# A change to a kernel

A Trainium2 kernel in raw Bass. Each change is traced through the code before it is run; then its result is given, and at the end why.

## The inputs

From the reference program:

~~~python
D_MODEL = 1024
BATCH = 1
SEQ = 512
DEPTH = 1
MEM_TOKENS = 256
D_FF = 2816
NORM_EPS = 1e-6
GDN_HEADS = 4
GDN_HEAD_DIM = 128
GDN_WIDTH = GDN_HEADS * GDN_HEAD_DIM
GDN_CONV = 4
GDN_CHUNK = 64
MOBA_HEADS = 4
MOBA_HEAD_DIM = 64
MOBA_WIDTH = MOBA_HEADS * MOBA_HEAD_DIM
MOBA_BLOCK = 256
MOBA_TOPK = 3
MOBA_Q_BLOCK = 128
MEM_HEADS = 4
MEM_HEAD_DIM = 64
MEM_WIDTH = MEM_HEADS * MEM_HEAD_DIM
D_MIX = GDN_WIDTH + MOBA_WIDTH + MEM_WIDTH
IN_SPLITS = (GDN_WIDTH, GDN_WIDTH, GDN_WIDTH, GDN_WIDTH, GDN_HEADS, GDN_HEADS,
             MOBA_WIDTH, MOBA_WIDTH, MOBA_WIDTH, MEM_WIDTH)
kernel_name = "hymba_gdn_moba_macaron_layer"
_drawn_inputs = setup_inputs
def setup_inputs(seed: int = 0) -> dict:
    key = jax.random.key(seed)
    ks = jax.random.split(key, 24)
    f32 = jnp.float32
    L = DEPTH
    d_in = sum(IN_SPLITS)
    def dense(k, fan_in, fan_out):
        return jax.random.normal(k, (L, fan_in, fan_out), f32) * fan_in ** -0.5
    def gain(k, n):
        return 1.0 + 0.02 * jax.random.normal(k, (L, n), f32)
    dt = jnp.exp(jax.random.uniform(ks[8], (L, GDN_HEADS), f32, math.log(1e-3), math.log(1e-1)))
    return {
        "x": jax.random.normal(ks[0], (BATCH, SEQ, D_MODEL), f32),
        "mem": jax.random.normal(ks[1], (BATCH, MEM_TOKENS, D_MODEL), f32),
        "ffn1_norm": gain(ks[2], D_MODEL),
        "ffn1_w_gate": dense(ks[3], D_MODEL, D_FF),
        "ffn1_w_up": dense(ks[4], D_MODEL, D_FF),
        "ffn1_w_down": dense(ks[5], D_FF, D_MODEL),
        "mix_norm": gain(ks[6], D_MODEL),
        "w_in": dense(ks[7], D_MODEL, d_in),
        "gdn_conv_w": jax.random.normal(ks[9], (L, GDN_CONV, 3 * GDN_WIDTH), f32) * GDN_CONV ** -0.5,
        "gdn_a_log": jnp.log(jax.random.uniform(ks[10], (L, GDN_HEADS), f32, 1.0, 16.0)),
        "gdn_dt_bias": dt + jnp.log(-jnp.expm1(-dt)),
        "gdn_out_norm": gain(ks[11], GDN_HEAD_DIM),
        "moba_q_norm": gain(ks[12], MOBA_HEAD_DIM),
        "moba_k_norm": gain(ks[13], MOBA_HEAD_DIM),
        "mem_norm": gain(ks[14], D_MODEL),
        "w_mem_kv": dense(ks[15], D_MODEL, 2 * MEM_WIDTH),
        "mem_q_norm": gain(ks[16], MEM_HEAD_DIM),
        "mem_k_norm": gain(ks[17], MEM_HEAD_DIM),
        "w_out": dense(ks[18], D_MIX, D_MODEL),
        "ffn2_norm": gain(ks[19], D_MODEL),
        "ffn2_w_gate": dense(ks[20], D_MODEL, D_FF),
        "ffn2_w_up": dense(ks[21], D_MODEL, D_FF),
        "ffn2_w_down": dense(ks[22], D_FF, D_MODEL),
    }
def setup_inputs(seed=0):
    import zlib
    import numpy as np
    out = dict(_drawn_inputs(seed))
    spreads = {}
    factors = {'ffn1_norm': 5.773,
     'mix_norm': 4.022,
     'gdn_out_norm': 20.352,
     'moba_q_norm': 196.241,
     'moba_k_norm': 144.86,
     'mem_norm': 32.981,
     'mem_q_norm': 27.458,
     'mem_k_norm': 33.616,
     'ffn2_norm': 34.517}
    for name, (base, spread) in spreads.items():
        noise = np.random.default_rng([zlib.crc32(name.encode()), seed]).standard_normal(out[name].shape)
        drawn = base * np.exp(spread * noise) if base else spread * noise
        out[name] = __import__('jax').numpy.asarray(drawn.astype(out[name].dtype))
    for name, factor in factors.items():
        out[name] = (out[name] * factor).astype(out[name].dtype)
    return out
~~~

## The kernel

This version passes the check below. Parts that the changes do not touch are left out, as marked.

~~~python
from contextlib import ExitStack
import concourse.bass as bass
from concourse import mybir
F32 = mybir.dt.float32
F32R = mybir.dt.float32r
ALU = mybir.AluOpType
ACT = mybir.ActivationFunctionType
AX = mybir.AxisListType
P = 128
T = 512
NC_ = T // P
D = 1024
KD = D // P
M = 256
MC = M // P
FG = 2816 // 256
H = 4
# ... lines 18 to 21 left out
SLOPES = [2.0 ** (-8.0 * (h + 1) / H) for h in range(H)]
# ... lines 23 to 33 left out
C_ID, C_UP, C_ONE, C_NEG, C_LEV = 0, P, 2 * P, 3 * P, 4 * P
# ... lines 35 to 45 left out
def build(nc, stream, x_in, mem_in, ab_in, small_in, const_in, out):
    with ExitStack() as ctx:
# ... lines 48 to 70 left out
        rtm, _, _ = place("rtm", [P, 3, NC_])
        rmem, _, _ = place("rmem", [P, 2, MC])
        msq_, _, _ = place("stat_mean", [P, 48])
        root, _, _ = place("stat_root", [P, 48])
        newt, _, _ = place("stat_newton", [P, 48])
        inv0, _, _ = place("stat_inv", [P, 48])
        rqk, _, _ = place("rqk", [P, 8, NC_])
# ... lines 78 to 80 left out
        gates, _, _ = place("gates", [P, 16, 16])
# ... lines 82 to 92 left out
        mv, _, _ = place("mv", [P, NC_, M])
        ck, _, _ = place("ck", [P, 2, M])
        cv, _, _ = place("cv", [P, MC, M])
# ... lines 96 to 115 left out
        mem_prob = [place(f"mem_prob{i}", [P, M], at=(spare if i < 2 else xt_at + two + one) + i % 2 * M * 4)[0]
# ... lines 117 to 128 left out
        memx, _, nxt = place("memx", [P, KD, M], at=kt_at)
        memhi, _, nxt = place("memhi", [P, KD, M], F32R, at=nxt)
        memlo, _, nxt = place("memlo", [P, KD, M], F32R, at=nxt)
        memsq, _, _ = place("memsq", [P, KD, M], at=cq_at)
        warm, _, _ = place("warm", [P, T], F32R, at=mid)
        msum, _, nxt2 = place("msum", [P, M], at=nxt2)
        mksq, _, nxt2 = place("mksq", [P, 2, M], at=nxt2)
        ck_rows, _, _ = place("ck_rows", [P, MC, M], at=spare)
        assert nxt2 <= z_at
        ahi2, _, _ = place("ahi2", [P, KD, T], F32R, at=kt_at)
        alo2, _, _ = place("alo2", [P, KD, T], F32R, at=z_at)
        sqx2, _, nxt2 = place("sqx2", [P, KD, T], at=mid + 2 * T * 4)
        sum2_hi, sum2_lo, ones_r = (place(f"sum2_{i}", [P, T], F32R, at=nxt2 - (KD - i) * T * 4)[0] for i in (1, 2, 7))
        x_hi, x_lo, x_sq = (ahi, ahi, ahi2), (alo, alo, alo2), (sqx, sqx, sqx2)
        assert nxt <= top
        psum = [ctx.enter_context(nc.psum_tensor(f"bank{i}", [P, T], F32)) for i in range(8)]
        ident, upper = cst[:, C_ID:C_ID + P], cst[:, C_UP:C_UP + P]
        ones, negmask = cst[:, C_ONE:C_ONE + P], cst[:, C_NEG:C_NEG + P]
        headsel = cst[:, C_SEL:C_SEL + 2]
        def level(l):
            return cst[:, C_LEV + l * DH:C_LEV + (l + 1) * DH]
        def over_heads(ap):
            return ap.unsqueeze(1).broadcast_to([P, H, DH])
        def heads(bank):
            return psum[bank][:, :].rearrange("p (h t) -> p h t", h=H)
        def pairs_of(bank):
            return psum[bank][:, :].rearrange("p (j h t) -> p j h t", j=2, h=H)
        half = (slice(0, DH), slice(DH, P))
        def turned(q, r):
            return slice(P * q + DH * r, P * q + DH * r + DH)
        def product(q, r):
            return slice(M + P * r + DH * q, M + P * r + DH * q + DH)
        def y_out(j, q):
            return slice(P * j + DH * q, P * j + DH * q + DH)
        def s_out(j, q):
            return slice(M + P * j + DH * q, M + P * j + DH * q + DH)
        def step(bank):
            return psum[bank][:, M:T].rearrange("p (j q t) -> p j q t", j=2, q=2)
        def col(c):
            return small[:, c:c + 1]
# ... lines 169 to 175 stand in the diff
            return gates[:, n, :].rearrange("p (h c) -> p h c", h=H)
        def gcol(n, h, c):
            return gates[:, n, h * NC_ + c:h * NC_ + c + 1]
        cst_in, masks_in, small_sem, ab_sem, out_done = (
            sem(n) for n in ("cst_in", "masks_in", "small_sem", "ab_sem", "out_done"))
        mem_sems = [sem(f"mem_in{i}") for i in range(2)]
        w0_in = [sem(f"w0_in{i}") for i in range(NP - 1)]
        half_in = [sem(f"half_in{i}") for i in range(3)]
        warm_ready = sem("warm_ready")
        piece_hi, piece_lo = sem("piece_hi"), sem("piece_lo")
        gain_ready, cv_raw = sem("gain_ready"), sem("cv_raw")
        x_sem = [sem(f"x_in{i}") for i in range(NP)]
        raw_in = [sem(f"raw_in{i}") for i in range(RAW)]
        w_hi, w_lo, w_used = sem("w_hi"), sem("w_lo"), sem("w_used")
        cv_ready = sem("cv_ready")
        dve_chain = sem("dve_chain")
        ab_hi, ab_lo = sem("ab_hi"), sem("ab_lo")
        mem_hi, mem_lo, mem_sq, mem_sum, mem_stat = (
            sem(n) for n in ("mem_hi", "mem_lo", "mem_sq", "mem_sum", "mem_stat"))
        ck_ps, rm_ready = sem("ck_ps"), sem("rm_ready")
        ck_raw, ck_sq, rmk_ready, ckbc_ps, ck_ready = (
            sem(n) for n in ("ck_raw", "ck_sq", "rmk_ready", "ckbc_ps", "ck_ready"))
        mean_ready, root_ready = sem("mean_ready"), sem("root_ready")
        a_hi, a_lo, sq_ready, stat_done = sem("a_hi"), sem("a_lo"), sem("sq_ready"), sem("stat_done")
        rtm_ready, rbc_ps, r_ready = sem("rtm_ready"), sem("rbc_ps"), sem("r_ready")
        gate_done, gate_scaled, silu_done, up_done = (
            sem(n) for n in ("gate_done", "gate_scaled", "silu_done", "up_done"))
        silu_scaled, h_done, h_hi, h_lo = sem("silu_scaled"), sem("h_done"), sem("h_hi"), sem("h_lo")
        down_done, x_added = sem("down_done"), sem("x_added")
        p_done, p_evac, conv_done, qkv_ready = sem("p_done"), sem("p_evac"), sem("conv_done"), sem("qkv_ready")
        sqk_ready, z_ready = sem("sqk_ready"), sem("z_ready")
        qk_rows, qk_row_sb, qk_turned, qk_read = (
            sem(n) for n in ("qk_rows", "qk_row_sb", "qk_turned", "qk_read"))
        sqa_ready, sqa_used = sem("sqa_ready"), sem("sqa_used")
        att_summed, att_row_sb = sem("att_summed"), sem("att_row_sb")
        g_dve, g_act, g_pe = sem("g_dve"), sem("g_act"), sem("g_pe")
        gates_ready, rqk_ready, ratt_ready = sem("gates_ready"), sem("rqk_ready"), sem("ratt_ready")
# ... lines 213 to 290 left out
        def _(pool):
# ... lines 292 to 294 left out
            def split(u, count):
                pool.wait_ge(w_hi, count + 1)
                nc.gpsimd.tensor_tensor(wlo[:, u % RING, :], raw[:, u % RAW, :],
                                        whi[:, u % RING, :].bitcast(F32), ALU.subtract).then_inc(w_lo, 1)
# ... lines 299 to 341 left out
        def _(act):
            A = nc.scalar
            def weight_hi(u, count=None, loads=None):
# ... lines 345 to 349 left out
                A.activation(whi[:, u % RING, :], raw[:, u % RAW, :], ACT.Copy).then_inc(w_hi, 1)
            def sqrt(n, width, c0=0):
                act.wait_ge(mean_ready, n + 1)
                A.activation(root[:, c0:c0 + width], msq_[:, c0:c0 + width], ACT.Sqrt).then_inc(root_ready, 1)
# ... lines 354 to 360 left out
            def part_hi(u, c0, c1, landed, count, done):
                act.wait_ge(landed, count)
                A.activation(whi[:, u % RING, c0:c1], raw[:, u % RAW, c0:c1], ACT.Copy).then_inc(done, 1)
            def x_high(stage, gain, d):
                A.activation(x_hi[stage][:, d, :], x[:, d, :], ACT.Copy, scale=col(gain + d)).then_inc(a_hi, 1)
# ... lines 366 to 380 left out
            A.activation(gain_qk[:, 0:1], col(S_MQ), ACT.Copy, scale=col(S_MK)).then_inc(gain_ready, 1)
            A.activation(gain_qk[:, 1:2], col(S_CQ), ACT.Copy, scale=col(S_CK)).then_inc(gain_ready, 1)
            for d in range(KD):
                x_square(0, d)
            for i in range(2):
                act.wait_ge(mem_sems[i], 16)
                for k in range(4 * i, 4 * i + 4):
                    A.activation(memhi[:, k, :], memx[:, k, :], ACT.Copy, scale=col(S_GMEM + k)).then_inc(mem_hi, 1)
# ... lines 389 to 395 left out
            A.activation(abhi[:], abr[:], ACT.Copy).then_inc(ab_hi, 1)
            sqrt(0, NC_)
            weight_hi(4)
            act.wait_ge(ck_ps, 2)
            for c in range(MC):
                A.activation(ck_rows[:, c, :], psum[4 + c][:, 0:M], ACT.Copy).then_inc(ck_raw, 1)
                A.activation(mksq[:, c, :], psum[4 + c][:, 0:M], ACT.Square).then_inc(ck_sq, 1)
            def ffn_last(f, units):
# ... lines 404 to 409 left out
                for a in range(2):
                    act.wait_ge(h_done, 2 * i + (n0 + a + 1))
                    A.activation(hhi[:, a, :], gbuf[:, a, :], ACT.Copy).then_inc(h_hi, 1)
                for u in units:
                    weight_hi(u)
            def ffn_pair(f, j):
                n0, u0 = 2 * FG * f, U_FFN[f]
                for b in range(2):
# ... lines 418 to 424 left out
                    for a in range(2):
                        act.wait_ge(h_done, 4 * j + (n0 + 2 * b + a + 1))
                        A.activation(hhi[:, 2 * b + a, :], gbuf[:, a, :], ACT.Copy).then_inc(h_hi, 1)
# ... lines 428 to 433 left out
            def qk_square(q):
                act.wait_ge(qkv_ready, q + 1)
# ... lines 436 to 438 left out
            def qk_row_copy(g):
                act.wait_ge(qk_rows, g + 1)
                A.activation(sqk[:, 0, :], psum[6][:], ACT.Copy).then_inc(qk_row_sb, 1)
            x_parts(1, S_GM, lambda d: act.wait_ge(x_added, KD * (FG - 1) + d + 1))
            for n in range(6):
                weight_hi(U_IN + n + 2)
                if n == 0:
                    sqrt(1, NC_)
                    sqrt(2, MC)
                    sqrt(3, 4 * MC)
                for q in (2 * n, 2 * n + 1):
                    act.wait_ge(conv_done, q + 1)
                    A.activation(qkv[:, q, :], psum[CONV_BANKS[q % 2]][:], ACT.Silu).then_inc(qkv_ready, 1)
# ... lines 452 to 466 left out
            def att_row_copy():
                act.wait_ge(att_summed, 1)
                A.activation(sqa[:, 2, :], psum[7][:], ACT.Copy).then_inc(att_row_sb, 1)
# ... lines 470 to 474 left out
            def prep_keys(c):
                act.wait_ge(prep_ps[3], c + 1)
                for h in range(H):
                    A.activation(kt[:, c, h, :], heads(PREP_BANKS[c][1])[:, h, :], ACT.Copy,
                                 scale=gcol(G_ET, h, c)).then_inc(kt_ready, 1)
            def prep_values(c):
                act.wait_ge(prep_ps[4], c + 1)
                for h in range(H):
                    A.activation(qkv[:, 8 + h, c * P:(c + 1) * P], heads(PREP_BANKS[c][2])[:, h, :],
                                 ACT.Copy, scale=gcol(G_IRK, h, c)).then_inc(bv_ready, 1)
            def level_copy(pair, l):
                act.wait_ge(y_ps, n_y(pair, l) + 1)
                if l < LAST:
                    for e in range(2):
                        A.activation(ty[pair][:, :, M + P * e:M + P * (e + 1)],
                                     psum[Y_BANKS[e]][:, 0:M].rearrange("p (j t) -> p j t", j=2),
                                     ACT.Copy).then_inc(y_sb, 1)
                    A.activation(ty[pair][:, :, 0:M], psum[T_BANK][:, :].rearrange("p (j t) -> p j t", j=2),
                                 ACT.Copy).then_inc(y_sb, 1)
                else:
                    y = ty[pair][half[1], :, :].rearrange("p j t -> p (j t)")[:, 0:T]
                    A.activation(y, psum[Y_BANKS[0]][half[1], :], ACT.Copy).then_inc(y_sb, 1)
                    for r in reversed(half):
                        A.activation(xt[r, 2 * pair:2 * pair + 2, :, r], pairs_of(T_BANK)[r, :, :, :],
                                     ACT.Copy).then_inc(y_sb, 1)
            def mem_weights(p, e):
# ... lines 501 to 505 left out
                A.activation(mem_prob[a % 4][:, :], psum[SCORE_BANKS[e]][:, 0:M], ACT.Exp,
                             bias=negmax[:, a % 4:a % 4 + 1], scale=ratt[:, 4 + t, c, e:e + 1],
                             accum_out=rowsum[:, a % 4:a % 4 + 1]).then_inc(exp_done, 1)
            def mem_copy(p):
                act.wait_ge(pt_ps, p + 1)
                A.activation(mem_ptr[:], psum[TURN_BANKS[0]][:, :].rearrange("p (e b t) -> p e b t", e=2, b=MC),
                             ACT.Copy).then_inc(pt_sb, 1)
            def weights(p, e):
# ... lines 514 to 518 left out
                A.activation(prob[a % 4][:, 0:w], prob[a % 4][:, 0:w], ACT.Exp, bias=negmax[:, a % 4:a % 4 + 1],
                             scale=SLOPES[2 * t + e], accum_out=rowsum[:, a % 4:a % 4 + 1]).then_inc(exp_done, 1)
            def copy_both(p):
                n = p // 2 + 1
                act.wait_ge(pt_ps, n_turn(p) + 1)
                A.activation(ptr[p % 2][:, :, 0:n, :], psum[TURN_BANKS[0]][:, 0:2 * n * P].rearrange(
                    "p (e b t) -> p e b t", e=2, b=n), ACT.Copy).then_inc(pt_sb, 1)
            def copy(p, e):
                n = p // 2 + 1
                act.wait_ge(pt_ps, n_turn(p) + e + 1)
                A.activation(ptr[p % 2][:, e, 0:n, :], heads(TURN_BANKS[e])[:, 0:n, :], ACT.Copy).then_inc(pt_sb, 1)
            def result(p):
                c, t = divmod(p, 2)
                act.wait_ge(pv_done, NM + p + 1)
                A.activation(ahi[:, 4 + t, c * P:(c + 1) * P], psum[TURN_BANKS[0]][:, 0:P], ACT.Copy).then_inc(yb_hi, 1)
            def mem_result(t):
                act.wait_ge(ym_ready, NM)
                A.activation(ahi[:, 6 + t, :], cq[:, t, :], ACT.Copy).then_inc(ym_hi, 1)
            def scan_v(c):
                act.wait_ge(v_ps, c + 1)
                if c >= 1:
                    act.wait_ge(o_ps, c)
                A.activation(vsb[:], heads(SCAN_BANK), ACT.Copy).then_inc(v_sb, 1)
            def o_row_copy():
                act.wait_ge(o_rows, NC_ - 1)
                act.wait_ge(s_upd, 4 * (NC_ - 1))
                act.wait_ge(o_ps, NC_ - 1)
                A.activation(state[:, 0, 0:NC_ - 1, :], heads(STAT_BANK)[:, 0:NC_ - 1, :], ACT.Copy).then_inc(o_row_sb, 1)
            def silu_z(t):
                act.wait_ge(p_evac, 22 + t + 1)
                A.activation(z[:, t, :], z[:, t, :], ACT.Silu).then_inc(z_ready, 1)
            def scan_o(c):
                act.wait_ge(o_ps, c + 1)
                A.activation(qkv[:, 0:H, c * P:(c + 1) * P], heads(O_BANKS[c]), ACT.Copy).then_inc(o_sb, 1)
                A.activation(qkv[:, H:2 * H, c * P:(c + 1) * P], heads(O_BANKS[c]), ACT.Square).then_inc(o_sb, 1)
            sqrt(4, 32)
            weight_hi(U_IN + 8)
            act.wait_ge(g_dve, 1)
# ... lines 557 to 571 stand in the diff
            sqrt(5, 16, 32)
            act.wait_ge(gates_ready, 1)
            prep_decay(0)
            square(2)
            weight_hi(U_IN + 10)
            mem_weights(0, 0)
            mem_weights(0, 1)
            square(3)
            prep_keys(0)
            prep_values(0)
            square(4)
            prep_decay(1)
            square(5)
            att_row_copy()
            weight_hi(U_IN + 11)
            prep_keys(1)
            prep_values(1)
            sqrt(6, 32)
            mem_weights(1, 0)
            mem_weights(1, 1)
            mem_copy(0)
            level_copy(0, 1)
            weight_hi(U_OUT)
            mem_weights(2, 0)
            mem_weights(2, 1)
            mem_copy(1)
            level_copy(0, 2)
            mem_weights(3, 0)
            mem_weights(3, 1)
            mem_copy(2)
            level_copy(0, 3)
            weight_hi(U_OUT + 1)
            mem_weights(4, 0)
# ... lines 605 to 642 left out
            weights(3, 1)
            scan_v(1)
            result(2)
            level_copy(1, 4)
            copy_both(3)
            weights(4, 0)
            weights(4, 1)
            scan_o(1)
            result(3)
            level_copy(1, 5)
            copy(4, 0)
            copy(4, 1)
            weights(5, 0)
            weights(5, 1)
            result(4)
            mem_result(0)
            mem_result(1)
            level_copy(1, 6)
            copy(5, 0)
            copy(5, 1)
            weights(6, 0)
            weights(6, 1)
            result(5)
            scan_v(2)
            weights(7, 0)
            weights(7, 1)
            copy(6, 0)
            copy(6, 1)
            result(6)
            scan_o(2)
            scan_v(3)
            copy(7, 0)
            copy(7, 1)
# ... lines 676 to 687 stand in the diff
                    act.wait_ge(pv_done, 2 * NM)
                A.activation(ahi[:, h, :], qkv[:, 8 + h, :], ACT.Copy).then_inc(y_hi, 1)
            weight_hi(U_OUT + 3)
            weight_hi(U_OUT + 4)
            x_parts(2, S_G2, lambda d: act.wait_ge(xo_added, d + 1), U_OUT + 5)
            weight_hi(U_FFN[1] + 2)
            act.wait_ge(mean_ready, 9)
            A.activation(x_sq[2][:, 4, :], psum[STAT_BANKS[2][1]][:], ACT.Sqrt).then_inc(root_ready, 1)
            with act.Fori(0, FG // 2) as j:
                ffn_pair(1, j)
            ffn_last(1, ())
        @block.vector
        def _(dve):
            V = nc.vector
            links = [0]
            def link(ins):
                links[0] += 1
                ins.then_inc(dve_chain, 1)
                dve.wait_ge(dve_chain, links[0])
            def mean(n, src, dst, scale):
                V.tensor_scalar(dst, src, scale, EPS, ALU.mult, ALU.add).then_inc(mean_ready, 1)
                dve.wait_ge(mean_ready, n + 1)
            def rsqrt(n, width, dst, done, c0=0):
                cols = slice(c0, c0 + width)
                m, y, t, i0 = msq_[:, cols], root[:, cols], newt[:, cols], inv0[:, cols]
                dve.wait_ge(root_ready, n + 1)
                link(V.reciprocal(i0, y))
                link(V.scalar_tensor_tensor(out=t, in0=m, scalar=-0.5, in1=i0, op0=ALU.mult, op1=ALU.mult))
                link(V.tensor_tensor(t, t, i0, ALU.mult))
                V.scalar_tensor_tensor(out=dst, in0=t, scalar=1.5, in1=i0, op0=ALU.add,
                                       op1=ALU.mult).then_inc(done, 1)
            def x_low(stage, gain, d):
                dve.wait_ge(a_hi, KD * stage + d + 1)
                V.scalar_tensor_tensor(out=x_lo[stage][:, d, :], in0=x[:, d, :], scalar=col(gain + d),
                                       in1=x_hi[stage][:, d, :].bitcast(F32), op0=ALU.mult,
                                       op1=ALU.subtract).then_inc(a_lo, 1)
            def sum_tiles(sq, done):
                link(V.tensor_tensor(sq[:, 0:4, :], sq[:, 0:4, :], sq[:, 4:8, :], ALU.add))
                link(V.tensor_tensor(sq[:, 0:2, :], sq[:, 0:2, :], sq[:, 2:4, :], ALU.add))
                V.tensor_tensor(sq[:, 0, :], sq[:, 0, :], sq[:, 1, :], ALU.add).then_inc(done, 1)
            def x_stat(stage, n):
# ... lines 729 to 735 left out
                mean(n, psum[STAT_BANKS[stage][0]][:, 0:NC_], msq_[:, 0:NC_], 1.0 / D)
                rsqrt(n, NC_, rtm[:, stage, :], rtm_ready)
# ... lines 738 to 746 left out
            def x_stat_wide(stage, n):
# ... lines 748 to 750 left out
                link(V.tensor_tensor(sq[:, 0:4, :], sq[:, 0:4, :], sq[:, 4:8, :], ALU.add))
                link(V.tensor_copy(ones_r[:, 0:P], ones))
                link(V.tensor_tensor(sq[:, 0:2, :], sq[:, 0:2, :], sq[:, 2:4, :], ALU.add))
                link(V.tensor_tensor(wide, sq[:, 0, :], sq[:, 1, :], ALU.add))
                link(V.tensor_copy(sum2_hi[:], wide))
                V.tensor_tensor(sum2_lo[:], wide, sum2_hi[:].bitcast(F32), ALU.subtract).then_inc(sum_ready, 1)
# ... lines 757 to 759 left out
                dve.wait_ge(root_ready, n + 1)
                link(V.reciprocal(sq[:, 5, :], sq[:, 4, :]))
                link(V.scalar_tensor_tensor(out=total, in0=wide, scalar=-0.5, in1=sq[:, 5, :],
                                            op0=ALU.mult, op1=ALU.mult))
                link(V.tensor_tensor(total, total, sq[:, 5, :], ALU.mult))
                V.scalar_tensor_tensor(out=rbc[:], in0=total, scalar=1.5, in1=sq[:, 5, :], op0=ALU.add,
                                       op1=ALU.mult).then_inc(r_ready, 1)
                dve.wait_ge(r_ready, stage + 1)
            def part_lo(u, c0, c1, split, count, done):
                dve.wait_ge(split, count)
                V.tensor_tensor(wlo[:, u % RING, c0:c1], raw[:, u % RAW, c0:c1],
                                whi[:, u % RING, c0:c1].bitcast(F32), ALU.subtract).then_inc(done, 1)
            def mem_low(k0, k1):
                for k in range(k0, k1):
                    dve.wait_ge(mem_hi, k + 1)
                    V.scalar_tensor_tensor(out=memlo[:, k, :], in0=memx[:, k, :], scalar=col(S_GMEM + k),
                                           in1=memhi[:, k, :].bitcast(F32), op0=ALU.mult,
                                           op1=ALU.subtract).then_inc(mem_lo, 1)
# ... lines 778 to 791 left out
            def mem_sums():
                dve.wait_ge(mem_sq, 1)
                link(V.tensor_tensor(memsq[:, 0:4, :], memsq[:, 0:4, :], memsq[:, 4:8, :], ALU.add))
                link(V.tensor_tensor(memsq[:, 0:2, :], memsq[:, 0:2, :], memsq[:, 2:4, :], ALU.add))
                V.tensor_tensor(msum[:, :], memsq[:, 0, :], memsq[:, 1, :], ALU.add).then_inc(mem_sum, 1)
            def mem_norms():
                dve.wait_ge(mem_stat, 1)
                mean(2, psum[7][:, 0:MC], msq_[:, 0:MC], 1.0 / D)
                rsqrt(2, MC, rmem[:, 0, :], rm_ready)
# ... lines 801 to 803 left out
                link(V.tensor_tensor(rmem[:, 1, :], rmem[:, 0, :], rmem[:, 0, :], ALU.mult))
                by_head = rmem[:, 0:2, :].unsqueeze(3).broadcast_to([P, 2, MC, H])
                link(V.scalar_tensor_tensor(out=msq_[:, 0:4 * MC].rearrange("p (c h) -> p c h", c=MC), in0=rmk[:],
                                            scalar=1.0 / DH, in1=by_head[:, 1, :, :], op0=ALU.mult, op1=ALU.mult))
                mean(3, msq_[:, 0:4 * MC], msq_[:, 0:4 * MC], 1.0)
                rsqrt(3, 4 * MC, rmk[:].rearrange("p c h -> p (c h)"), dve_chain)
                links[0] += 1
                dve.wait_ge(dve_chain, links[0])
                link(V.tensor_tensor(rmk[:], rmk[:], by_head[:, 0, :, :], ALU.mult))
# ... lines 813 to 835 left out
            def ffn_low(n_of, b):
                for a in range(2):
                    dve.wait_ge(h_hi, n_of(a) + 1)
                    V.tensor_tensor(hlo[:, 2 * b + a, :], gbuf[:, a, :], hhi[:, 2 * b + a, :].bitcast(F32),
                                    ALU.subtract).then_inc(h_lo, 1)
            def ffn_add(before, d):
                dve.wait_ge(down_done, before + (d + 1))
                V.scalar_tensor_tensor(out=x[:, d, :], in0=psum[4 + d % 4][:], scalar=0.5, in1=x[:, d, :],
                                       op0=ALU.mult, op1=ALU.add).then_inc(x_added, 1)
            def ffn(f):
# ... lines 846 to 848 left out
                if f == 0:
                    dve.wait_ge(ab_hi, 1)
                    V.tensor_tensor(ablo[:], abr[:], abhi[:].bitcast(F32), ALU.subtract).then_inc(ab_lo, 1)
                    mem_sums()
                    dve.wait_ge(ck_ps, MC)
                    for c in range(MC):
                        V.tensor_copy(cv[:, c, :], psum[4 + c][:, M:2 * M]).then_inc(cv_raw, 1)
                    dve.wait_ge(ck_sq, MC)
                    link(V.tensor_reduce(rmk[:].rearrange("p c h -> p (c h)"),
                                         mksq[:].rearrange("p c (h d) -> p (c h) d", h=H), AX.X, ALU.add))
# ... lines 859 to 874 left out
            V.memset(cin[:, :, 0:3], 0.0).then_inc(dve_chain, 1)
            links[0] += 1
            x_stat(1, 1)
            dve.wait_ge(dve_chain, links[0])
            def evacuate(q, dst):
                dve.wait_ge(p_done, q + 1)
                V.tensor_tensor(dst, psum[in_bank(q)][:], rbc[:], ALU.mult).then_inc(p_evac, 1)
            def conv(q):
                o, i = psum[CONV_BANKS[q % 2]][:], cin[:, q % 2, :]
                dve.wait_ge(p_evac, q + 1)
                if q >= 2:
                    dve.wait_ge(qkv_ready, q - 1)
                w = S_CONV + 4 * q
                link(V.tensor_scalar(o, i[:, 0:T], col(w), None, ALU.mult))
                for j in (1, 2):
                    link(V.scalar_tensor_tensor(out=o, in0=i[:, j:j + T], scalar=col(w + j), in1=o,
                                                op0=ALU.mult, op1=ALU.add))
                V.scalar_tensor_tensor(out=o, in0=i[:, 3:3 + T], scalar=col(w + 3), in1=o,
                                       op0=ALU.mult, op1=ALU.add).then_inc(conv_done, 1)
            turned_sums = psum[7][:].rearrange("p (c j t) -> p j c t", c=NC_, j=4)[:, :, :, 0]
            def token_sums(ap):
                return ap.rearrange("p (j c) -> p j c", j=4)
            for q in range(12):
                if q == 2:
                    ck_scale()
                if q == 5:
                    ck_finish()
                if q >= 2:
                    dve.wait_ge(conv_done, q - 1)
                evacuate(q, cin[:, q % 2, 3:3 + T])
                conv(q)
                if q == 9:
                    dve.wait_ge(qk_turned, 1)
                    V.tensor_scalar(token_sums(msq_[:, 0:16]), turned_sums, 1.0, EPS, ALU.mult,
                                    ALU.add).then_inc(qk_read, 1)
            def mv_evacuate(c):
                q = 12 + c
# ... lines 912 to 918 stand in the diff
                links[0] += 2
# ... lines 920 to 964 stand in the diff
                rsqrt(5, 16, ratt[:, 4:6, :, :].rearrange("p t c e -> p (t c e)"), dve_chain, 32)
                links[0] += 1
                dve.wait_ge(dve_chain, links[0])
                r = ratt[:, 4:6, :, :].rearrange("p t c e -> p (t c e)")
                V.tensor_scalar(r, r, SCALE, None, ALU.mult).then_inc(ratt_ready, 1)
            def qk_norm():
                dve.wait_ge(sqa_used, 3)
                mean(6, psum[7][:].rearrange("p (c j t) -> p j c t", c=NC_, j=4)[:, :, :, 0:2],
                     msq_[:, 0:32].rearrange("p (j c e) -> p j c e", j=4, c=NC_), 1.0 / DH)
            def qk_norm_end():
                rsqrt(6, 32, ratt[:, 0:4, :, :].rearrange("p t c e -> p (t c e)"), dve_chain)
                links[0] += 1
                dve.wait_ge(dve_chain, links[0])
                for h in range(H):
                    r = ratt[:, h // 2, :, h % 2]
                    V.tensor_scalar(r, r, SCALE / SLOPES[h], None, ALU.mult).then_inc(ratt_ready, 1)
            def mk_scale(t):
                dve.wait_ge(mkbc_ps, t + 1)
                V.scalar_tensor_tensor(out=mk[:, t, :], in0=psum[0][:], scalar=gain_qk[:, 0:1],
                                       in1=mk[:, t, :], op0=ALU.mult, op1=ALU.mult).then_inc(mk_ready, 1)
            def prep_decay(c):
                dve.wait_ge(prep_ps[0], c + 1)
                if 1 <= c <= 2:
                    dve.wait_ge(at_ready, 2 * c)
                    dve.wait_ge(pt_ready, c)
                for h in range(H):
                    i = V.scalar_tensor_tensor(out=decs[c][:, h, :], in0=heads(PREP_BANKS[c][0])[:, h, :],
                                               scalar=gcol(G_GK, h, c), in1=negmask, op0=ALU.subtract, op1=ALU.add)
                i.then_inc(dpre, 1)
            def prep(c):
                kb = PREP_BANKS[c][1]
                dve.wait_ge(dexp, c + 1)
                if c >= 2:
# ... lines 998 to 1017 left out
            def level_zero(pair):
                dve.wait_ge(bt_ps, pair + 1)
                V.tensor_tensor(xn[pair][:].rearrange("p j h t -> p (j h) t"),
                                cst[:, C_IDC:C_IDC + DH].unsqueeze(1).broadcast_to([P, 2 * H, DH]),
                                psum[Y_BANKS[0]][:, :].rearrange("p (m t) -> p m t", m=2 * H),
                                ALU.subtract).then_inc(x_upd, 2)
            def level_update(pair, l):
                dve.wait_ge(xyx_ps, n_y(pair, l) + 1)
                if l < LAST:
                    dve.wait_ge(x_upd, n_x(pair, l))
                    for e in range(2):
                        x_e = xn[pair][:, :, e::2, :]
                        V.tensor_tensor(x_e, x_e, step(Y_BANKS[e]), ALU.subtract).then_inc(x_upd, 1)
# ... lines 1031 to 1033 left out
            def mem_max(p, e):
# ... lines 1035 to 1038 left out
                link(V.tensor_reduce(rowmax[:, m4], psum[SCORE_BANKS[e]][:, 0:M], AX.X, ALU.max))
                V.tensor_scalar(negmax[:, m4], rowmax[:, m4], ratt[:, 4 + t, c, e:e + 1], -1.0, ALU.mult,
                                ALU.mult).then_inc(nm_ready, 1)
            def row_max(p, e):
# ... lines 1043 to 1050 left out
                link(V.scalar_tensor_tensor(out=prob[a % 4][:, 0:w], in0=psum[SCORE_BANKS[e]][:, 0:w],
                                            scalar=ratt[:, t, c, e:e + 1], in1=rel, op0=ALU.mult, op1=ALU.add))
                link(V.tensor_reduce(rowmax[:, m4], prob[a % 4][:, 0:w], AX.X, ALU.max))
                V.tensor_scalar(negmax[:, m4], rowmax[:, m4], -SLOPES[2 * t + e], None, ALU.mult).then_inc(nm_ready, 1)
            def scaled(a, tile):
                m4 = slice(a % 4, a % 4 + 1)
                dve.wait_ge(exp_done, a + 1)
                link(V.reciprocal(rowinv[:, m4], rowsum[:, m4]))
# ... lines 1059 to 1062 left out
            def scale(p, e):
# ... lines 1064 to 1069 left out
            def result_low(p):
                c, t = divmod(p, 2)
                dve.wait_ge(yb_hi, p + 1)
                V.tensor_tensor(alo[:, 4 + t, c * P:(c + 1) * P], psum[TURN_BANKS[0]][:, 0:P],
                                ahi[:, 4 + t, c * P:(c + 1) * P].bitcast(F32), ALU.subtract).then_inc(yb_lo, 1)
            def mem_low_part(t):
                dve.wait_ge(ym_hi, t + 1)
                V.tensor_tensor(alo[:, 6 + t, :], cq[:, t, :], ahi[:, 6 + t, :].bitcast(F32),
                                ALU.subtract).then_inc(ym_lo, 1)
            def scan_r(c):
# ... lines 1080 to 1082 left out
                for h in range(H):
                    V.scalar_tensor_tensor(out=rsb[:, h, :], in0=heads(SCAN_BANK)[:, h, :], scalar=gcol(G_SR, h, c),
                                           in1=qkv[:, 8 + h, c * P:(c + 1) * P], op0=ALU.mult,
                                           op1=ALU.add).then_inc(r_sb, 1)
            def scan_s(c):
# ... lines 1088 to 1090 left out
                else:
                    dve.wait_ge(s_upd, 4 * c)
                    for h in range(H):
                        V.scalar_tensor_tensor(out=state[:, (c + 1) % 2, h, :], in0=state[:, c % 2, h, :],
                                               scalar=gcol(G_EGL, h, c), in1=heads(SCAN_BANK)[:, h, :],
                                               op0=ALU.mult, op1=ALU.add).then_inc(s_upd, 1)
# ... lines 1097 to 1174 left out
            scale(0, 0)
            scale(0, 1)
# ... lines 1177 to 1182 left out
            scale(1, 0)
            scale(1, 1)
# ... lines 1185 to 1189 left out
            scale(2, 0)
            scale(2, 1)
# ... lines 1192 to 1196 left out
            scale(3, 0)
            scale(3, 1)
# ... lines 1199 to 1203 left out
            scale(4, 0)
            scale(4, 1)
# ... lines 1206 to 1210 left out
            scale(5, 0)
            scale(5, 1)
# ... lines 1213 to 1218 left out
            scale(6, 0)
            scale(6, 1)
# ... lines 1221 to 1224 left out
            scale(7, 0)
            scale(7, 1)
# ... lines 1227 to 1229 left out
            link(V.tensor_tensor(inv0[:, 0:16], rq, rq, ALU.mult))
            dve.wait_ge(o_stat, 2)
            link(V.scalar_tensor_tensor(out=newt[:, 0:16].rearrange("p (h c) -> p h c", h=H),
# ... lines 1233 to 1235 left out
            mean(7, newt[:, 0:16], msq_[:, 0:16], 1.0)
            rsqrt(7, 16, gates[:, G_GC, :], dve_chain)
            links[0] += 1
            dve.wait_ge(dve_chain, links[0])
            V.tensor_tensor(gates[:, 0:8, :], gates[:, G_GC:G_GC + 1, :].broadcast_to([P, 8, 16]),
                            rq.unsqueeze(1).broadcast_to([P, 8, 16]), ALU.mult).then_inc(ro_ready, 1)
# ... lines 1242 to 1244 left out
            for h in range(H):
                yv = qkv[:, 8 + h, :]
                dve.wait_ge(obc_ps, h + 1)
                link(V.scalar_tensor_tensor(out=yv, in0=psum[h][:], scalar=col(S_OG), in1=qkv[:, h, :],
                                            op0=ALU.mult, op1=ALU.mult))
                V.tensor_tensor(yv, yv, z[:, h, :], ALU.mult).then_inc(y_tm, 1)
                if h >= 1:
                    dve.wait_ge(y_hi, h)
                    V.tensor_tensor(alo[:, h - 1, :], qkv[:, 7 + h, :], ahi[:, h - 1, :].bitcast(F32),
                                    ALU.subtract).then_inc(y_lo, 1)
            dve.wait_ge(y_hi, H)
            V.tensor_tensor(alo[:, H - 1, :], qkv[:, 11, :], ahi[:, H - 1, :].bitcast(F32),
                            ALU.subtract).then_inc(y_lo, 1)
            for d in range(KD):
                dve.wait_ge(wo_ps, d + 1)
                V.tensor_tensor(x[:, d, :], x[:, d, :], psum[4 + d % 4][:], ALU.add).then_inc(xo_added, 1)
# ... lines 1261 to 1268 left out
        def _(pe):
# ... lines 1270 to 1281 left out
            def x_stats(stage):
                pe.wait_ge(sum_ready, stage + 1)
                for c in range(NC_):
                    i = E.matmul(psum[STAT_BANKS[stage][0]][:, c:c + 1], x_sq[stage][:, 0, c * P:(c + 1) * P], ones[:, 0:1],
# ... lines 1286 to 1305 left out
            def x_spread(stage):
                pe.wait_ge(rtm_ready, stage + 1)
                for c in range(NC_):
                    i = spread(STAT_BANKS[stage][1], c * P, rtm[:, stage, c:c + 1].broadcast_to([P, P]))
                i.then_inc(rbc_ps, 1)
            def mem_keys_values():
                for k in range(KD):
# ... lines 1313 to 1319 left out
                    for c in range(MC):
                        i = split_product(psum[4 + c][:], wparts(U_MEM + k // 4, k % 4, 0, 2 * M, 2 * M),
# ... lines 1322 to 1325 left out
            def mem_stats():
                pe.wait_ge(mem_sum, 1)
                for c in range(MC):
                    i = E.matmul(psum[7][:, c:c + 1], msum[:, c * P:(c + 1) * P], ones[:, 0:1], start=True, stop=True)
                i.then_inc(mem_stat, 1)
            def ck_turn():
                pe.wait_ge(rmk_ready, 2)
                pe.wait_ge(r_ready, 2)
                for j in range(2):
                    for c in range(MC):
                        i = E.transpose(psum[CK_BANK][:, j * M + c * P:j * M + (c + 1) * P],
# ... lines 1337 to 1458 left out
            def qk_sums(g):
                pe.wait_ge(sqk_ready, 4 * g + 4)
                for j in range(4):
                    i = E.matmul(psum[6][32 * j:32 * j + 32, :], ones[:, 0:32], sqk[:, j, :], start=True, stop=True)
# ... lines 1463 to 1506 left out
            def gate_sums():
                pe.wait_ge(g_dve, 3)
                E.matmul(psum[6][:, 64:80], upper, gates[:, G_G, :], start=True, stop=True)
                E.matmul(psum[6][:, 80:96], ones, gates[:, G_G, :], start=True, stop=True).then_inc(g_pe, 1)
            def prep_decay(c):
                if c == 0:
                    pe.wait_ge(gates_ready, 1)
                    pe.wait_ge(qkv_ready, 12)
# ... lines 1515 to 1520 left out
                for h in range(H):
                    i = E.matmul(heads(PREP_BANKS[c][0])[:, h, :], gcol(G_G, h, c).broadcast_to([P, P]), upper,
# ... lines 1523 to 1569 left out
            def level_first(pair, l):
# ... lines 1571 to 1576 left out
                if l < LAST:
# ... lines 1578 to 1584 left out
                    for j in range(2):
                        for q in range(2):
                            i = E.transpose(psum[T_BANK][:, M * j + P * q:M * j + P * q + P],
# ... lines 1588 to 1616 left out
            def mem_scores(p):
# ... lines 1618 to 1625 left out
                for e in range(2):
                    E.matmul(psum[SCORE_BANKS[e]][:, 0:M], cq[half[e], t, cs], ck[half[e], t, :], start=True,
# ... lines 1628 to 1738 left out
            def o_stats(c):
# ... lines 1740 to 1743 left out
                for h in range(H):
                    if c < NC_ - 1:
                        i = E.matmul(psum[STAT_BANK][32 * h:32 * h + 32, cs], ones[:, 0:32], qkv[:, H + h, cs],
                                     start=True, stop=True)
                    else:
                        m = c * P + 32 * h
                        i = E.matmul(psum[STAT_BANK][:, m:m + 1], qkv[:, H + h, cs], ones[:, 0:1], start=True,
# ... lines 1751 to 1934 left out
            E.transpose(psum[0][:, 0:P], gates[:, 0:8, :].rearrange("p n m -> p (n m)"), ident).then_inc(ro_turned, 1)
# ... lines 1936 to 1981 left out
def kernel(**inputs):
# ... lines 1983 to 1999 left out
    units = first[:2] + [w_kv[DH * 8 * i:DH * 8 * (i + 1)].reshape(4, P, 2 * M).transpose(1, 0, 2).reshape(P, 8 * M)
# ... lines 2001 to 2012 left out
    arrays = {
        "stream": np.stack(units),
        "x_in": a["x"][0].T.reshape(KD, P, T).transpose(1, 0, 2),
        "mem_in": a["mem"][0].T.reshape(KD, P, M).transpose(1, 0, 2),
# ... lines 2017 to 2027 left out
~~~

## The check

Each version is built for the chip and then run in the instruction-level simulator with its race detector on. The run must end, and the outputs must be finite and agree with the reference within bounds. A version can fail by a data race, a semaphore race, a deadlock, NaN or inf, wrong values, a read of memory that it has not written, or a refusal by the build. The simulator fills memory that was never written with NaN and refuses most reads of bytes that still belong to an earlier tile. The race detector takes semaphore waits and drains, with what follows from them, as order. Queue order serves between TensorE's matmuls and transposes, except in the row-tile case below; on another engine it does not order a compute instruction's write after an earlier compute instruction's read, whatever the distance. It also counts as data races, when nothing orders them, two engines on one PSUM bank and 32-partition quadrant, reads included; two matmuls from different row tiles of one tiling mode into one bank and quadrant; and two Pool instructions in which different Q7 cores both read or both write the same 16 partitions, the cores being counted from each operand's start partition. A wait on an engine's compute instruction covers its earlier compute instructions. Most reads of SBUF or PSUM bytes last written under another tensor's name are refused, padding included.

## Change 1, to the kernel above

~~~diff
--- before.py
+++ after.py
@@ -169,7 +169,9 @@
         (G_A, G_B, G_NEG, G_EXP, G_LN, G_G, G_EB, G_BETA, G_GC, G_GL, G_GT, G_EG, G_EGL, G_ET,
          G_RKB, G_SR) = range(16)
         G_GK = G_EXP
-        G_IRK, G_LB = G_NEG, G_SR
+        G_IRK, G_LB = G_NEG, G_BETA
+        qk_inv, gate_a, gate_beta, gate_sum, k_mean, k_inv = (
+            psum[5][:, a:a + n] for a, n in ((0, 32), (32, 16), (48, 16), (64, 16), (80, 16), (96, 16)))
         def gate(n, m=1):
             return gates[:, n:n + m, :]
         def gate_hc(n):
@@ -557,15 +559,18 @@
             A.activation(gate(G_EXP), gate(G_NEG), ACT.Exp).then_inc(g_act, 1)
             A.activation(gate(G_EB), gate(G_B), ACT.Exp, scale=-1.0).then_inc(g_act, 1)
             A.activation(rowmax[:], small[:, S_ALOG:S_ALOG + H], ACT.Exp).then_inc(g_act, 1)
-            act.wait_ge(g_dve, 2)
-            A.activation(gate(G_LN), gate(G_EXP), ACT.Ln).then_inc(g_act, 1)
-            A.activation(gate(G_LB), gate(G_EB), ACT.Ln).then_inc(g_act, 1)
+            act.wait_ge(g_act, 2)
+            A.activation(gate(G_LN), gate(G_EXP), ACT.Ln, bias=ones[:, 0:1]).then_inc(g_act, 1)
+            A.activation(gate(G_LB), gate(G_EB), ACT.Ln, bias=ones[:, 0:1]).then_inc(g_act, 1)
             act.wait_ge(rqk_ready, 1)
             act.wait_ge(g_act, 4)
             A.activation(gates[:, G_GK, :], rqk[:, H:2 * H, :].rearrange("p h c -> p (h c)"),
                          ACT.Ln).then_inc(g_act, 1)
+            A.activation(rqk[:, 0:H, :], rqk[:, 0:H, :], ACT.Copy, scale=float(P) ** -0.5).then_inc(g_act, 1)
             act.wait_ge(g_dve, 4)
             A.activation(gate(G_EG, 3), gate(G_GC, 3), ACT.Exp).then_inc(g_act, 1)
+            act.wait_ge(g_act, 8)
+            A.activation(gates[:, G_SR, :], gates[:, G_EG, :], ACT.Copy, scale=-1.0).then_inc(g_act, 1)
             square(0)
             weight_hi(U_IN + 9)
             square(1)
@@ -676,12 +681,10 @@
             result(7)
             scan_o(3)
             o_row_copy()
-            silu_z(0)
-            silu_z(1)
-            silu_z(2)
-            silu_z(3)
+            sqrt(7, 16)
+            for t in range(H):
+                silu_z(t)
             weight_hi(U_OUT + 2)
-            sqrt(7, 16)
             for h in range(H):
                 act.wait_ge(y_tm, h + 1)
                 if h == 0:
@@ -912,7 +915,7 @@
                 tile = psum[in_bank(q)]
                 dve.wait_ge(p_done, q + 1)
                 V.tensor_scalar(mv[:, c, :], tile[:, 0:M], rtm[:, 1, c:c + 1], None, ALU.mult).then_inc(dve_chain, 1)
-                V.scalar_tensor_tensor(out=gate_hc(G_A)[:, :, c], in0=tile[:, M:M + H], scalar=rtm[:, 1, c:c + 1],
+                V.scalar_tensor_tensor(out=gate_a.rearrange("p (h c) -> p h c", h=H)[:, :, c], in0=tile[:, M:M + H], scalar=rtm[:, 1, c:c + 1],
                                        in1=small[:, S_DT:S_DT + H], op0=ALU.mult, op1=ALU.add).then_inc(dve_chain, 1)
                 V.tensor_scalar(gate_hc(G_B)[:, :, c], tile[:, M + H:MV], rtm[:, 1, c:c + 1], None,
                                 ALU.mult).then_inc(p_evac, 1)
@@ -920,45 +923,54 @@
             dve.wait_ge(qk_turned, 2)
             dve.wait_ge(qk_read, 1)
             mean(4, turned_sums, token_sums(msq_[:, 16:32]), 1.0)
+            dve.wait_ge(qkv_ready, 12)
+            V.tensor_copy(k_mean, msq_[:, 16:32]).then_inc(dve_chain, 1)
+            links[0] += 1
             mv_evacuate(0)
             mv_evacuate(1)
             dve.wait_ge(conv_done, 12)
-            rsqrt(4, 32, rqk[:].rearrange("p t c -> p (t c)"), rqk_ready)
+            dve.wait_ge(root_ready, 5)
+            link(V.reciprocal(qk_inv, root[:, 0:32]))
+            t = newt[:, 0:32]
+            link(V.scalar_tensor_tensor(out=t, in0=msq_[:, 0:32], scalar=-0.5, in1=qk_inv, op0=ALU.mult, op1=ALU.mult))
+            link(V.tensor_tensor(t, t, qk_inv, ALU.mult))
+            V.scalar_tensor_tensor(out=rqk[:].rearrange("p t c -> p (t c)"), in0=t, scalar=1.5, in1=qk_inv,
+                                   op0=ALU.add, op1=ALU.mult).then_inc(rqk_ready, 1)
             mv_evacuate(2)
             mv_evacuate(3)
             dve.wait_ge(p_evac, 16)
             dve.wait_ge(dve_chain, links[0])
-            V.scalar_tensor_tensor(out=gate(G_NEG), in0=gate(G_A), scalar=-1.0, in1=gate(G_A), op0=ALU.mult,
+            link(V.tensor_copy(gates[:, G_A, :], gate_a))
+            V.scalar_tensor_tensor(out=gates[:, G_NEG, :], in0=gate_a, scalar=-1.0, in1=gates[:, G_A, :], op0=ALU.mult,
                                    op1=ALU.min).then_inc(g_dve, 1)
-            dve.wait_ge(g_act, 1)
-            V.tensor_scalar(gate(G_EXP), gate(G_EXP), 1.0, None, ALU.add).then_inc(dve_chain, 1)
-            links[0] += 1
             dve.wait_ge(g_act, 2)
-            link(V.tensor_scalar(gate(G_EB), gate(G_EB), 1.0, None, ALU.add))
-            V.reciprocal(gate(G_BETA), gate(G_EB)).then_inc(g_dve, 1)
+            link(V.tensor_scalar(gate_beta, gates[:, G_EB, :], 1.0, None, ALU.add))
+            V.reciprocal(gate_beta, gate_beta).then_inc(g_dve, 1)
             evacuate(16, cq[:, 0, :])
             dve.wait_ge(g_act, 4)
-            link(V.scalar_tensor_tensor(out=gate(G_LN), in0=gate(G_A), scalar=0.0, in1=gate(G_LN), op0=ALU.max,
+            link(V.scalar_tensor_tensor(out=gate_sum, in0=gate_a, scalar=0.0, in1=gates[:, G_LN, :], op0=ALU.max,
                                         op1=ALU.add))
-            V.scalar_tensor_tensor(out=gate_hc(G_G), in0=gate_hc(G_LN), scalar=-1.0,
+            V.scalar_tensor_tensor(out=gate_hc(G_G), in0=gate_sum.rearrange("p (h c) -> p h c", h=H), scalar=-1.0,
                                    in1=rowmax[:].unsqueeze(2).broadcast_to([P, H, NC_]), op0=ALU.mult,
                                    op1=ALU.mult).then_inc(g_dve, 1)
             dve.wait_ge(g_pe, 1)
             link(V.tensor_copy(gates[:, G_GC:G_GC + 2, :], psum[6][:, 64:96].rearrange("p (n m) -> p n m", n=2)))
-            V.tensor_tensor(gate(G_GT), gate(G_GL), gate(G_GC), ALU.subtract).then_inc(g_dve, 1)
+            V.tensor_tensor(gates[:, G_GT, :], psum[6][:, 80:96], gates[:, G_GC, :], ALU.subtract).then_inc(g_dve, 1)
             evacuate(17, cq[:, 1, :])
             dve.wait_ge(g_act, 7)
-            link(V.scalar_tensor_tensor(out=gate(G_GK), in0=gate(G_GK), scalar=-2.0, in1=gate(G_GC), op0=ALU.mult,
-                                        op1=ALU.add))
-            link(V.tensor_tensor(gate(G_GK), gate(G_GK), gate(G_LB), ALU.add))
             rq = rqk[:, 0:H, :].rearrange("p h c -> p (h c)")
             rk = rqk[:, H:2 * H, :].rearrange("p h c -> p (h c)")
-            link(V.tensor_tensor(gates[:, G_RKB, :], rk, gates[:, G_BETA, :], ALU.mult))
-            link(V.tensor_scalar(gate(G_SR), gate(G_EG), -1.0, None, ALU.mult))
-            link(V.tensor_tensor(gates[:, G_IRK, :], rk, msq_[:, 16:32], ALU.mult))
-            link(V.tensor_tensor(gates[:, G_ET, :], rk, gates[:, G_ET, :], ALU.mult))
-            link(V.tensor_tensor(gates[:, G_ET, :], gates[:, G_RKB, :], gates[:, G_ET, :], ALU.mult))
-            V.tensor_scalar(rq, rq, float(P) ** -0.5, None, ALU.mult).then_inc(gates_ready, 1)
+            V.tensor_copy(k_inv, rk).then_inc(dve_chain, 1)
+            V.tensor_tensor(gates[:, G_IRK, :], rk, k_mean, ALU.mult).then_inc(dve_chain, 1)
+            V.tensor_tensor(gates[:, G_RKB, :], rk, gate_beta, ALU.mult).then_inc(dve_chain, 1)
+            links[0] += 3
+            link(V.scalar_tensor_tensor(out=gate_sum, in0=psum[6][:, 64:80], scalar=1.0, in1=gates[:, G_LB, :],
+                                        op0=ALU.mult, op1=ALU.add))
+            link(V.scalar_tensor_tensor(out=gates[:, G_GK, :], in0=gates[:, G_GK, :], scalar=-2.0, in1=gate_sum,
+                                        op0=ALU.mult, op1=ALU.add))
+            dve.wait_ge(g_act, 9)
+            link(V.tensor_tensor(gate_sum, k_inv, gates[:, G_ET, :], ALU.mult))
+            V.tensor_tensor(gates[:, G_ET, :], gates[:, G_RKB, :], gate_sum, ALU.mult).then_inc(gates_ready, 1)
             def mem_norm():
                 dve.wait_ge(sqa_used, 2)
                 mean(5, psum[7][:, 32:48], msq_[:, 32:48], 1.0 / DH)
~~~

### Trace

1. The hunks, in order.
   a. `G_LB` moves from row `G_SR` to row `G_BETA`. Six views of `psum[5]` appear: `qk_inv` 0:32, `gate_a` 32:48, `gate_beta` 48:64, `gate_sum` 64:80, `k_mean` 80:96, `k_inv` 96:112.
   b. ACT: both Ln operations take `bias=ones[:, 0:1]` and wait on `g_act` 2 instead of `g_dve` 2. A scale of `rqk[:, 0:H, :]` and a negated copy into `G_SR` are added, each incrementing `g_act`.
   c. ACT: `sqrt(7, 16)` moves before the `silu_z` calls and before `weight_hi(U_OUT + 2)`.
   d. DVE: `mv_evacuate` writes `gate_a` in PSUM.
   e. DVE: a wait on `qkv_ready` 12, a copy to `k_mean`, `rsqrt(4)` written inline, and rearranged gate arithmetic with waits on `g_act` 2, 4, 7 and 9.

2. The `g_act` count is rebuilt first. `Exp` of `G_NEG` gives 1, `Exp` to `G_EB` 2, `rowmax` 3, `G_LN` 4, `G_LB` 5, `G_GK` 6, the `rqk` scale 7, the three-row `Exp` 8, and the `G_SR` copy 9. The old three-row `Exp` was 7. Does DVE's wait on 7 now admit an early read of `G_ET`? After 7 DVE reads `rk`, `k_mean`, `gate_beta`, `psum[6]`, `G_LB` (5) and `G_GK` (6). The reads of `G_ET` follow `dve.wait_ge(g_act, 9)`. The counts agree.

3. Could the ACT chain read its own results too early? Ln of `G_EXP` and `G_EB` follows `act.wait_ge(g_act, 2)`. The write to `G_GK`, which is row `G_EXP`, follows `act.wait_ge(g_act, 4)`, so Ln's read of that row has ended. The `G_SR` copy reads `G_EG` after 8. Only ACT increments `g_act` in the printed lines, and an ACT queue is strict FIFO, so each target names one increment.

4. The bias operand is a `[P, 1]` SBUF pointer, which the Trainium skill on ScalarE allows. Is `ones` loaded by then? PE's `x_stats` multiplied with `ones[:, 0:1]`; DVE's `mean` takes its result, and ACT's `sqrt` waits on `mean_ready`. That chain orders the constant load before the bias read.
   The math holds: `Ln(1 + exp(-|a|))` and `Ln(1 + exp(-b))` replace the DVE additions, whose waits on `g_act` 1 vanish with their block.

5. Does DVE still order its own `gate_beta` write before the later read? The in-place reciprocal follows a `link` and gives `g_dve` 2. ACT no longer waits for that. PE's `gate_sums` does `pe.wait_ge(g_dve, 3)`, which covers the earlier increment, and DVE later does `dve.wait_ge(g_pe, 1)`. The product into `G_RKB` comes after, so it is ordered.

6. The one-PSUM-input rule on VectorE is tested per instruction.
   - inline rsqrt: `msq_` or `t` in SBUF with `qk_inv`;
   - `G_NEG`: `gate_a` with the SBUF copy in `G_A`;
   - `gate_sum`: `gate_a` with `G_LN`, later `psum[6]` with `G_LB`;
   - `G_GT`: `psum[6]` with `G_GC`;
   - `G_GK`: its own SBUF row with `gate_sum`;
   - `G_IRK`, `G_RKB`, `G_ET`: one PSUM view each.
   None has two. All PSUM outputs are fp32, so the 4-byte write rule of the Trainium skill on PSUM is met. No new operand goes to GpSimd.

7. DVE hazards inside the reused columns. `gate_sum` is written under `link`, read by the `G_G` operation (`g_dve` 3, confirmed through `g_pe` 1), then rewritten after that wait. Its second value is read by the `G_GK` instruction under `link`, and the third write follows. `gate_a` receives four column sets c = 0..3, sixteen columns in all, then `dve.wait_ge(dve_chain, links[0])` and `p_evac` 16 precede the reads. The `k_mean` copy adds 1 to both chain and `links[0]`; the three operations after `g_act` 7 add 3 to each. First trip, middle and last keep the counter equal to the increments.

8. Could `msq_` or `rqk` be disturbed? `k_mean` takes `msq_[:, 16:32]` after `mean(4)` waited on itself, and later links outlast it. ACT's scale touches `rqk` rows 0:4, DVE reads rows 4:8; those are disjoint. The scale needs `rqk_ready` 1, given by the last rsqrt instruction. `rq` is scaled before `gates_ready`, since DVE waits for 9.

9. Is `psum[5]` free? The convolution banks are left out by name, but the new `dve.wait_ge(qkv_ready, 12)` stands before the first write there and covers every ACT `Silu` read of a convolution bank. Does it deadlock? ACT's last Silu needs `conv_done` 12, which DVE issues in the loop above; `weight_hi(U_IN + 7)` before it depends on earlier units, whose banks that same loop evacuates.
   PE writes to bank 5 in this window depend on `in_bank`, `PREP_BANKS` and `SCORE_BANKS`, which are left out. The printed `prep_decay(0)` on PE waits for `gates_ready` 1, which follows the last DVE access to bank 5.

10. DVE now reads `psum[6][:, 64:80]` later than before, after `g_act` 7. Could PE rewrite bank 6 first? The printed writers are `qk_sums`, which is finished before `qk_turned` 2, and `gate_sums` itself. The PE call order after that is left out; no printed line shows a writer before `gates_ready`.

11. `G_LB` now occupies `G_BETA`. The printed reader of beta, the `G_RKB` product, is switched to `gate_beta`. A reader in the omitted `prep` lines cannot be seen. `G_SR` is written once, by ACT, and `gates_ready` follows 9, so `scan_r` reads the negated decay.

12. Does the moved `sqrt(7, 16)` hang? It waits for `mean_ready` 8. `mean(7)` needs `o_stat` 2, fed by `scan_o(3)` and `o_row_copy`, both earlier on ACT. The printed reads of `z` come after `rsqrt(7)`. A dependence of `o_stats` on unit `U_OUT + 2` would close a cycle, but the printed `o_stats` reads only `qkv` and `ones`; the omitted PE order decides the rest.

13. No fault follows from printed lines. The riskiest access is DVE's use of bank 5 as scratch, closed against ACT by `qkv_ready` 12 and against the printed PE preparation by `gates_ready`. Remaining doubt lies in omitted bank assignments and PE order. The forecast is a pass.

Verdict before the run: it passes the check (chance of passing: 75 in 100).

### Result

The version passed the check.

## Why change 1 passed

A near version failed with a data race:

~~~text
RaceCondition: Single-core race (core 0)
READ(gates_68) without proper synchronization with prior op WRITE(gates_68) which is Activation instruction #170, but this READ is only synchronized with Activation instructions through #168.
Prior Instruction I-616 : ACT Activation wait:S[g_dve]>=1 out=[dt.float32@gates_68_set+48:[[256, 128], [1, 16]]] in=[dt.float32@gates_68_set+32:[[256, 128], [1, 16]], 0, 1, 0] func=ActivationFunctionType.Exp  update:S[g_act]++1
[cut]
~~~

From that version to this one:

~~~diff
--- before.py
+++ after.py
@@ -560,4 +560,5 @@
             A.activation(gate(G_EB), gate(G_B), ACT.Exp, scale=-1.0).then_inc(g_act, 1)
             A.activation(rowmax[:], small[:, S_ALOG:S_ALOG + H], ACT.Exp).then_inc(g_act, 1)
+            act.wait_ge(g_act, 2)
             A.activation(gate(G_LN), gate(G_EXP), ACT.Ln, bias=ones[:, 0:1]).then_inc(g_act, 1)
             A.activation(gate(G_LB), gate(G_EB), ACT.Ln, bias=ones[:, 0:1]).then_inc(g_act, 1)
~~~

The likeliest breaking place was ACT reading its own fresh `Exp` results. Before the change, `act.wait_ge(g_dve, 2)` stood ahead of the two `Ln` operations. DVE gave that increment only after `dve.wait_ge(g_act, 2)`, so the DVE round trip ordered both `Exp` writes before `Ln`. The change drops the round trip by folding the added one into `bias=ones[:, 0:1]`.

`act.wait_ge(g_act, 2)` now does the ordering. `Exp` into `G_EXP` gives 1 and `Exp` into `G_EB` gives 2. In the printed lines only ACT increments `g_act`.

The near version lacks just that line. Its message names I-616, an `Exp` that waits for `g_dve` 1, reads `gates` at +32 (row 2, `G_NEG`) and writes +48 (row 3, `G_EXP`). It is Activation #170, while the read is synchronized only through #168. The reader is cut, but the only printed read of that row before `G_GK` overwrites it is `Ln` of `gate(G_EXP)`, and the missing wait stands directly ahead of it.

The deciding rule comes from the check: waits and drains make order, and ACT's queue order does not make this read safe. The Trainium skill on VectorE reports a stale read of a ScalarE accumulator output by the next operation. Here two activations stand between `Exp` and the first `Ln`, so harm on a chip is unclear and not run.

The trace in hindsight. Step 3 decided it: "Ln of `G_EXP` and `G_EB` follows `act.wait_ge(g_act, 2)`". The recount to 9 in step 2 holds. Three steps overreach. Step 4 has the DVE additions vanish with their waits on `g_act` 1, but only the `G_EXP` addition and its wait go: the one on `G_EB` stays, now into `gate_beta` behind `dve.wait_ge(g_act, 2)`. Step 9's "the last DVE access to bank 5" is true only of the scratch use, since `psum[4 + d % 4]` after `wo_ps` reads bank 5 again at d = 1 and 5. Step 12's "printed reads of `z` come after `rsqrt(7)`" omits `silu_z`, which reads `z` on ACT after `sqrt(7, 16)` only. Step 13 ranks bank 5 riskiest; the near run shows step 3's place breaking. Steps 4, 9, 10, 11 and 12 lean partly on left-out lines; the pass settles in the simulator the doubts about bank 5, bank 6, beta readers and the moved `sqrt`.

To carry over. When a step moved off another engine removes a cross-engine wait, check whether that wait also ordered the remaining engine's reads after its own writes, and find the wait or drain that replaces it, here a wait on the engine's own semaphore.
